# A change to a kernel

A Trainium2 kernel in Tile for eight cores. Each change is traced through the code before it is run; then its result is given, and at the end why.

## The reference

~~~python
import jax, jax.numpy as jnp
from jax import lax
import numpy as np
D_MODEL = 2048
BATCH = 1
SEQ = 256
DEPTH = 2
CHUNK = 64
N_MIXERS = 2
N_HEADS = 16
HEAD_DIM = D_MODEL // N_HEADS
Q_BLOCK = 128
SGU_CHUNK = 128
SGU_WIDTH = D_MODEL
SGU_GROUPS = 16
SGU_GROUP_DIM = SGU_WIDTH // SGU_GROUPS
D_FF = 4 * D_MODEL
N_FOX = (DEPTH + 1) // 2
N_SGU = DEPTH // 2
EPS = 1e-6
NEG_INF = -1e30
kernel_name = "fox_gmlp_interleaved_hybrid"
def rmsnorm(x, g):
    xf = x.astype(jnp.float32)
    y = xf * lax.rsqrt(jnp.mean(xf * xf, axis=-1, keepdims=True) + EPS)
    return (y * g.astype(jnp.float32)).astype(x.dtype)
def forgetting_attention(h, w_in, b_f, g_q, g_k, w_out):
    B, S, _ = h.shape
    proj = h @ w_in
    q, k, v, f_logit = jnp.split(proj, [D_MODEL, 2 * D_MODEL, 3 * D_MODEL], axis=-1)
    q = q.reshape(B, S, N_HEADS, HEAD_DIM)
    k = k.reshape(B, S, N_HEADS, HEAD_DIM)
    v = v.reshape(B, S, N_HEADS, HEAD_DIM)
    q = rmsnorm(q, g_q).astype(jnp.float32) * (HEAD_DIM ** -0.5)
    k = rmsnorm(k, g_k).astype(jnp.float32)
    log_f = jax.nn.log_sigmoid((f_logit + b_f).astype(jnp.float32))
    c = jnp.cumsum(log_f, axis=1).transpose(0, 2, 1)
    outs = []
    for i in range(S // Q_BLOCK):
        q0 = i * Q_BLOCK
        kend = q0 + Q_BLOCK
        qb = q[:, q0:kend]
        kb = k[:, :kend]
        vb = v[:, :kend]
        s = jnp.einsum('bqhd,bkhd->bhqk', qb, kb)
        s = s + (c[:, :, q0:kend, None] - c[:, :, None, :kend])
        q_pos = q0 + jnp.arange(Q_BLOCK)
        k_pos = jnp.arange(kend)
        mask = k_pos[None, :] <= q_pos[:, None]
        s = jnp.where(mask[None, None], s, NEG_INF)
        p = jax.nn.softmax(s, axis=-1)
        outs.append(jnp.einsum('bhqk,bkhd->bqhd', p.astype(vb.dtype), vb))
    o = jnp.concatenate(outs, axis=1).reshape(B, S, D_MODEL)
    return o @ w_out
def spatial_gating(h, w_in, b_in, g_v, w_s, b_s, w_out):
    B, S, _ = h.shape
    uv = jax.nn.gelu(h @ w_in + b_in)
    u, v = jnp.split(uv, 2, axis=-1)
    n_chunks = S // SGU_CHUNK
    v = v.reshape(B, n_chunks, SGU_CHUNK, SGU_GROUPS, SGU_GROUP_DIM)
    v = rmsnorm(v, g_v)
    tril = jnp.tril(jnp.ones((SGU_CHUNK, SGU_CHUNK), dtype=bool))
    w_causal = jnp.where(tril[None], w_s, jnp.zeros_like(w_s))
    mixed = jnp.einsum('gts,bnsgd->bntgd', w_causal, v)
    mixed = mixed + b_s.T[None, None, :, :, None]
    gated = u * mixed.reshape(B, S, SGU_WIDTH)
    return gated @ w_out
def squared_relu_mlp(h, w1, w2):
    a = jax.nn.relu(h @ w1)
    return (a * a) @ w2
def setup_float32(seed: int = 0) -> dict:
    key = jax.random.key(0)
    ks = jax.random.split(key, 20)
    f32 = jnp.float32
    d_in = D_MODEL ** -0.5
    x = jax.random.normal(ks[0], (BATCH, SEQ, D_MODEL), f32)
    g_mix = 1.0 + 0.05 * jax.random.normal(ks[1], (DEPTH, D_MODEL), f32)
    g_mlp = 1.0 + 0.05 * jax.random.normal(ks[2], (DEPTH, D_MODEL), f32)
    fox_w_in = d_in * jax.random.normal(ks[3], (N_FOX, D_MODEL, 3 * D_MODEL + N_HEADS), f32)
    fox_b_f = jnp.linspace(2.0, 6.0, N_HEADS, dtype=f32)[None, :] + 0.1 * jax.random.normal(ks[4], (N_FOX, N_HEADS), f32)
    fox_g_q = 1.0 + 0.05 * jax.random.normal(ks[5], (N_FOX, HEAD_DIM), f32)
    fox_g_k = 1.0 + 0.05 * jax.random.normal(ks[6], (N_FOX, HEAD_DIM), f32)
    fox_w_out = d_in * jax.random.normal(ks[7], (N_FOX, D_MODEL, D_MODEL), f32)
    sgu_w_in = d_in * jax.random.normal(ks[8], (N_SGU, D_MODEL, 2 * SGU_WIDTH), f32)
    sgu_b_in = 0.02 * jax.random.normal(ks[9], (N_SGU, 2 * SGU_WIDTH), f32)
    sgu_g_v = 1.0 + 0.05 * jax.random.normal(ks[10], (N_SGU, SGU_GROUPS, SGU_GROUP_DIM), f32)
    sgu_w_s = 0.5 * SGU_CHUNK ** -0.5 * jax.random.normal(ks[11], (N_SGU, SGU_GROUPS, SGU_CHUNK, SGU_CHUNK), f32)
    sgu_b_s = 1.0 + 0.1 * jax.random.normal(ks[12], (N_SGU, SGU_GROUPS, SGU_CHUNK), f32)
    sgu_w_out = SGU_WIDTH ** -0.5 * jax.random.normal(ks[13], (N_SGU, SGU_WIDTH, D_MODEL), f32)
    mlp_w1 = d_in * jax.random.normal(ks[14], (DEPTH, D_MODEL, D_FF), f32)
    mlp_w2 = 0.5 * D_FF ** -0.5 * jax.random.normal(ks[15], (DEPTH, D_FF, D_MODEL), f32)
    return {"x": x, "g_mix": g_mix, "g_mlp": g_mlp,
            "fox_w_in": fox_w_in, "fox_b_f": fox_b_f, "fox_g_q": fox_g_q, "fox_g_k": fox_g_k, "fox_w_out": fox_w_out,
            "sgu_w_in": sgu_w_in, "sgu_b_in": sgu_b_in, "sgu_g_v": sgu_g_v, "sgu_w_s": sgu_w_s, "sgu_b_s": sgu_b_s, "sgu_w_out": sgu_w_out,
            "mlp_w1": mlp_w1, "mlp_w2": mlp_w2}
def reference_float32(x, g_mix, g_mlp, fox_w_in, fox_b_f, fox_g_q, fox_g_k, fox_w_out,
              sgu_w_in, sgu_b_in, sgu_g_v, sgu_w_s, sgu_b_s, sgu_w_out, mlp_w1, mlp_w2):
    for i in range(DEPTH):
        h = rmsnorm(x, g_mix[i])
        j = i // N_MIXERS
        if i % N_MIXERS == 0:
            x = x + forgetting_attention(h, fox_w_in[j], fox_b_f[j], fox_g_q[j], fox_g_k[j], fox_w_out[j])
        else:
            x = x + spatial_gating(h, sgu_w_in[j], sgu_b_in[j], sgu_g_v[j], sgu_w_s[j], sgu_b_s[j], sgu_w_out[j])
        h = rmsnorm(x, g_mlp[i])
        x = x + squared_relu_mlp(h, mlp_w1[i], mlp_w2[i])
    return x
_drawn_inputs = setup_float32
def setup_float32(seed=0):
    import zlib
    import numpy as np
    out = dict(_drawn_inputs(seed))
    spreads = {}
    factors = {'fox_g_q': 3.941, 'fox_g_k': 4.481, 'sgu_b_in': 5.017, 'sgu_g_v': 6.966}
    for name, (base, spread) in spreads.items():
        noise = np.random.default_rng([zlib.crc32(name.encode()), seed]).standard_normal(out[name].shape)
        drawn = base * np.exp(spread * noise) if base else spread * noise
        out[name] = __import__('jax').numpy.asarray(drawn.astype(out[name].dtype))
    for name, factor in factors.items():
        out[name] = (out[name] * factor).astype(out[name].dtype)
    return out
def setup_inputs():
    return {k: jnp.asarray(v).astype(jnp.bfloat16) for k, v in setup_float32(0).items()}
def reference(**inputs):
    out = reference_float32(**{k: v.astype(jnp.float32) for k, v in inputs.items()})
    return jax.tree.map(lambda v: v.astype(jnp.bfloat16), out)
~~~

## The kernel

This version passes the check below. Parts that the changes do not touch are left out, as marked.

~~~python
import concourse.bass as bass
from concourse import mybir
from concourse.masks import make_identity
BF = mybir.dt.bfloat16
F32 = mybir.dt.float32
AF = mybir.ActivationFunctionType
OP = mybir.AluOpType
AX = mybir.AxisListType
RG = [list(range(8))]
ALL = ("core_a", "core_b", "hbm")
P = 128
D = 2048
KT = 16
EPS = 1e-6
NEG = -1e30
DEPTH_DMA = 4
def input_shard_spec():
    return {
        "g_mlp": (None, ALL),
        "fox_b_f": (None, ALL),
        "fox_w_out": (None, None, ALL),
        "sgu_g_v": (None, ALL, None),
        "sgu_w_s": (None, ALL, None, None),
        "sgu_b_s": (None, ALL, None),
        "sgu_w_out": (None, None, ALL),
        "mlp_w1": (None, None, ALL),
        "mlp_w2": (None, ALL, None),
    }
def kernel(tc, ins, outs):
    nc = tc.nc
    with (
        tc.sbuf_pool(name="cst", bufs=1) as cst,
        tc.sbuf_pool(name="wts", bufs=3) as wts,
        tc.sbuf_pool(name="wk", bufs=2) as wk,
        tc.psum_pool(name="acc", bufs=4) as accp,
        tc.psum_pool(name="wm", bufs=1) as wmp,
        tc.psum_pool(name="sm", bufs=3) as smp,
    ):
        def cb(shape, dt, name):
            return cst.tile(shape, dt, name=name)
        ORDER = ["o", "xg1", "a2a0", "xg2", "g", "xg3", "a2a1", "fin"]
        NQ = 4
        QW = 256 // NQ
        rbuf = [[cb([P, 8, 256], BF, f"r{i}_{c}") for i in range(3)] for c in range(2)]
        recv = {("fw", 0): cb([P, 8, 2 * KT], BF, "fw")[:]}
        for i, n in enumerate(ORDER):
            for c in range(2):
                t = rbuf[c][i % 3]
                recv[n, c] = t[:]
                if c == 1 and n in ("a2a1", "fin"):
                    del recv[n, c]
                    tq = t[:].rearrange("p a b -> p (a b)").rearrange("p (q s f) -> p q s f", q=NQ, s=8)
                    for q in range(NQ):
                        recv[f"{n}q{q}", c] = tq[:, q]
                if n.startswith("xg"):
                    recv["s" + n, c] = cb([P, 8, 2], BF, f"r_s{n}{c}")[:]
        dmas = []
        DEP = mybir.DependencyInfo(mybir.DependencyClass.Sync, mybir.DependencyReason.DATA)
        def chain(i, small=False):
            if len(dmas) >= DEPTH_DMA:
                tc.add_manual_dep(i.ins, dmas[-DEPTH_DMA].ins.name, DEP, reason="dma depth")
            if not small:
                dmas.append(i)
        x0 = ins["x"][0]
        rows0 = cb([KT, P], BF, "rows0")
        nc.scalar.dma_start(out=rows0[:], in_=ins["g_mix"][0].rearrange("(k p) -> k p", p=P))
        gqk_r = cb([1, 2, P], BF, "gqk_r")
        bf_b = cb([P, 2], BF, "bf_b")
        fwm = cb([P, 2, KT], BF, "fwm")
        xt = []
        for c in range(2):
            xt.append(wk.tile([P, D], BF, name=f"x{c}", tag="b4", bufs=5))
        def load_x(c):
            for h in range(2):
                chain(nc.sync.dma_start(out=xt[c][:, h * 1024:(h + 1) * 1024], in_=x0[c * P:(c + 1) * P, h * 1024:(h + 1) * 1024]))
        load_x(0)
        load_x(1)
        pid = nc.sync.partition_id()
        def group():
            t = wts.tile([P, 4, 4096], BF, name="w", tag="w")
            return t
        pending = []
        PUMP = {
            ("o", 0): 5, ("xg1", 0): 28, ("a2a0", 0): 3, ("xg2", 0): 11, ("g", 0): 4, ("xg3", 0): 1000,
        }
        def release(key, gate):
            pump(PUMP.get(key, 0), gate)
        def pump(n, gate=None):
            for _ in range(min(n, len(pending))):
                i = pending.pop(0)()
                if gate is not None:
                    tc.add_manual_dep(i.ins, gate.ins.name, DEP, reason="dma gate")
                gate = None
        def load_w(t, i, src, nsplit=4, extra=()):
            k, n = src.shape[1], src.shape[2]
            tv = t[:, i, :].rearrange("p (k n) -> p k n", k=k)
            st = k // nsplit
            def piece(j):
                d = nc.sync.dma_start(out=tv[:, j * st:(j + 1) * st, :], in_=src[:, j * st:(j + 1) * st, :])
                chain(d)
                if j < len(extra):
                    chain(nc.sync.dma_start(out=extra[j][0], in_=extra[j][1]), True)
                return d
            for j in range(nsplit):
                pending.append(lambda j=j: piece(j))
            return tv
        wqv = ins["fox_w_in"][0].rearrange("(k p) n -> p k n", p=P)
        g0 = group()
        NR = 8
        rows = cb([NR, P], BF, "rows")
        xs = cb([P, 2, 256], BF, "xs")
        extra = [
            [
                (fwm[:], ins["fox_w_in"][0, bass.ds(pid * 256, 256), 6144:6160].rearrange("(k p) n -> p k n", p=P)),
                (gqk_r[:, 0, :], ins["fox_g_q"][0].unsqueeze(0)),
                (gqk_r[:, 1, :], ins["fox_g_k"][0].unsqueeze(0)),
                (bf_b[:], ins["fox_b_f"][0].partition_broadcast(P)),
            ],
# ... lines 119 to 126 left out
        pump(16)
        ident = cb([P, P], BF, "ident")
        make_identity(nc, ident[:])
        ones1 = cb([P, 1], BF, "ones1")
        nc.vector.memset(ones1[:], 1.0)
# ... lines 132 to 139 left out
        ucum = cb([P, P], BF, "ucum")
        nc.gpsimd.affine_select(out=ucum[:], in_=ones[:], pattern=[[1, P]], compare_op=OP.is_ge, fill=0.0, base=0, channel_multiplier=-1)
        zer = cb([P, P], BF, "zer")
        nc.vector.memset(zer[:], 0.0)
        pidg = nc.gpsimd.partition_id()
        pidv = nc.vector.partition_id()
        mask = cb([P, P], BF, "mask")
        nc.gpsimd.affine_select(out=mask[:], in_=zer[:], pattern=[[-1, P]], compare_op=OP.is_ge, fill=NEG, base=0, channel_multiplier=1)
        rD = float(D) ** 0.5
        rH = float(P) ** 0.5
        wg_ps = wmp.tile([P, 3, P], F32, name="warm")
        warm_ps, gqk_ps = wg_ps[:, 0, :], wg_ps[:, 1:3, :]
        gt0 = cb([P, KT], F32, "gt0")
        gt = cb([P, NR], F32, "gt")
        gqk = cb([P, 2, P], F32, "gqk")
        def warm(n):
            for _ in range(n):
                nc.tensor.matmul(warm_ps, lhsT=ones[:], rhs=ones[:], start=True, stop=True)
        def setup_g0():
            t = smp.tile([P, KT], BF, name="sm_g0", tag="sm")
            nc.tensor.transpose(t[:], rows0[:], ident[0:KT, 0:KT])
            nc.vector.tensor_scalar(gt0[:], t[:], rD, None, OP.mult)
        def setup_gqk():
            nc.tensor.matmul(gqk_ps, lhsT=ones[0:1, :], rhs=gqk_r[:], start=True, stop=True)
            return gqk_ps
        def setup_gqk2(t):
            nc.vector.tensor_scalar(gqk[:, 0, :], t[:, 0, :], rH * float(P) ** -0.5, None, OP.mult)
            nc.vector.tensor_scalar(gqk[:, 1, :], t[:, 1, :], rH, None, OP.mult)
        def setup_gt():
            t = smp.tile([P, NR], BF, name="sm_gt", tag="sm")
            nc.tensor.transpose(t[:], rows[:], ident[0:NR, 0:NR])
            nc.vector.tensor_scalar(gt[:, 0:6], t[:, 0:6], rD, None, OP.mult)
            nc.vector.tensor_copy(gt[:, 6:8], t[:, 6:8])
# ... lines 173 to 181 left out
        def load_mlp(l):
            v1 = ins["mlp_w1"][l].rearrange("(k p) n -> p k n", p=P)
            v2 = ins["mlp_w2"][l].rearrange("(k p) n -> p k n", p=P)
            ga = group()
            a = [load_w(ga, t, v1[:, :, t * 256:(t + 1) * 256]) for t in range(4)]
            gb = group()
            b = [load_w(gb, t, v2[:, :, t * 512:(t + 1) * 512]) for t in range(4)]
            bv = gb[:].rearrange("p t (k d f) -> p t k d f", k=8, d=2)
            return a, b, bv
        gvb = cb([P, 2, P], F32, "gvb")
        wsT = cb([P, 2, P], BF, "wsT")
        def setup_sgu():
            nc.vector.tensor_scalar(gvb[:], gv_b[:], rH, None, OP.mult)
            wsT_ps = smp.tile([P, 2, P], BF, name="sm_ws", tag="sm")
            for g in range(2):
                nc.tensor.transpose(wsT_ps[:, g, :], ws[:, g, :], ident[:])
            nc.vector.tensor_copy(wsT[:], wsT_ps[:])
            for g in range(2):
                nc.gpsimd.affine_select(out=wsT[:, g, :], in_=wsT[:, g, :], pattern=[[1, P]], compare_op=OP.is_ge, fill=0.0, base=0, channel_multiplier=-1)
# ... lines 201 to 203 left out
        w_si = [None, None]
# ... lines 205 to 214 left out
        with tc.collective(replica_groups=RG, shared_outs=all_recv, sems=len(recv)) as cc:
            sem = {k: cc.sems[i] for i, k in enumerate(recv)}
            def exchange(key, src):
                dst = recv[key]
                if key[0].startswith("a2a"):
                    n = cc.remote_dma_broadcast_einops(dst, src, remote_sem=sem[key], rearrange="R p S f -> S p R f")
                else:
                    n = cc.remote_dma_broadcast_einops(dst, src, remote_sem=sem[key], repeat="R p f -> S p R f")
                cc.wait_inc(sem[key], n, acquire=[dst])
                return dst
            def copy_xs(c):
                nc.gpsimd.tensor_copy(xs[:, c, :], xt[c][:, bass.ds(pidg * 256, 256)])
            def stage_res(c):
                t = smp.tile([P, 2, P], BF, name="sm_xr", tag="sm")
                for j in range(2):
                    nc.tensor.transpose(t[:, j, :], xs[:, c, j * P:(j + 1) * P], ident[:])
                hi = wk.tile([P, 2, P], BF, name=f"hi{c}")
                nc.scalar.copy(hi[:], t[:])
                res[c] = [hi]
            def mean_sq(ss, name):
                e = wk.tile([P, 1], F32, name="e" + name)
                nc.vector.tensor_scalar(e[:], ss, D * EPS, None, OP.add)
                return e
            def rsqrt(x, name, n=1):
                r = wk.tile([P, n], F32, name=name)
                nc.gpsimd.tensor_tensor(r[:], x, mhalf[:, 0:n], OP.pow)
                return r
            bulk = []
            busy = []
            R = {}
            def add(g):
                bulk.append(g)
                return g
            def fill(us, w=0.0):
                if busy:
                    return
                busy.append(1)
                while us > 0 and bulk:
                    t = next(bulk[0], None)
                    if t is None:
                        bulk.pop(0)
                    else:
                        us -= t
                busy.pop()
                warm(int(min(us, w) / 0.066))
            def until(g):
                while g in bulk:
                    fill(0.001)
            def run(g):
                for _ in g:
                    pass
            def stage_xs(c):
                ss2 = wk.tile([P, 2], F32, name="ss2")
                junk = wk.tile([P, 2, 1024], BF, name="junk", tag="b4", bufs=5)
                R["ss2", c] = ss2
                for h in range(2):
                    xh = xt[c][:, h * 1024:(h + 1) * 1024]
                    nc.scalar.activation(junk[:, h, :], xh, AF.Square, accum_out=ss2[:, h:h + 1])
            def stage_e(c):
                e = wk.tile([P, 1], F32, name="e0")
                nc.vector.scalar_tensor_tensor(e[:], R["ss2", c][:, 0:1], D * EPS, R["ss2", c][:, 1:2], OP.add, OP.add)
                R["e", c] = e
                R["rs", c] = rsqrt(e[:], "rs0")
                pe = wk.tile([P, 1], F32, name="pe")
                nc.vector.tensor_scalar(pe[:], e[:], P * EPS, None, OP.mult)
                R["pe", c] = pe
            def stage_x(c, nw=0):
                xgT = wk.tile([P, KT, P], BF, name="xgT", tag="b4", bufs=5)
                R["x", c] = xgT
                for b in range(4):
                    t = smp.tile([P, 4, P], BF, name="sm_xt", tag="sm")
                    for j in range(4):
                        k = b * 4 + j
                        nc.tensor.transpose(t[:, j, :], xt[c][:, k * P:(k + 1) * P], ident[:])
                    nc.vector.tensor_tensor(xgT[:, b * 4:b * 4 + 4, :], t[:], gt0[:, b * 4:b * 4 + 4].unsqueeze(2).to_broadcast([P, 4, P]), OP.mult)
                    warm(nw)
                    yield 0.27
            def mm_x(o, xgT, w, t=0.131, nw=0):
                for k in range(KT):
                    nc.tensor.matmul(o, lhsT=xgT[:, k, :], rhs=w[:, k, :], start=(k == 0), stop=(k == KT - 1))
                    if k % 4 == 3:
                        warm(nw)
                    if k < KT - 1:
                        yield t
            z = wk.tile([P, 2, 2], F32, name="z")
            def stage_z(c):
                ps = smp.tile([P, KT], F32, name="sm_z", tag="sm")
                run(mm_x(ps[:], R["x", c], R["fw"]))
                nc.vector.scalar_tensor_tensor(z[:, c, :], ps[:, bass.ds(pidv * 2, 2)], R["rs", c][:], bf_b[:], OP.mult, OP.add)
            def stage_gate_a():
                az = wk.tile([P, 2, 2], F32, name="az")
                nc.vector.scalar_tensor_tensor(az[:], z[:], -1.0, z[:], OP.mult, OP.min)
                mz = wk.tile([P, 2, 2], F32, name="mz")
                nc.vector.tensor_scalar(mz[:], z[:], -1.0, 0.0, OP.mult, OP.max)
                ez = wk.tile([P, 4], F32, name="ez")
                nc.gpsimd.tensor_tensor(ez[:], euler[:], az[:].rearrange("p a b -> p (a b)"), OP.pow)
                R["g"] = (mz, ez)
            def stage_gate_b():
                mz, ez = R["g"]
                lz = wk.tile([P, 2, 2], F32, name="lz")
                nc.scalar.activation(lz[:].rearrange("p a b -> p (a b)"), ez[:], AF.Ln, bias=1.0)
                R["g"] = (mz, lz)
            def stage_sp():
                mz, az = R["g"]
                sp = wk.tile([P, 2, 2], F32, name="sp")
                nc.vector.tensor_tensor(sp[:], mz[:], az[:], OP.add)
                nc.vector.tensor_copy(sp_all[:, :, :, 0], sp[:])
                nc.vector.tensor_tensor(sp_all[:, :, :, 1], sp[:], sp_all[:, :, :, 0], OP.subtract)
            def dummy_exp():
                dm = wk.tile([P, 1], F32, name="dm")
                nc.scalar.activation(dm[:], R["g"][1][:, 0, 0:1], AF.Exp, scale=-1.0)
            def stage_bias(c):
                s = accp.tile([P, 2, 256], F32, name="acc_s", tag="acc")
                for h in range(2):
                    nc.tensor.matmul(s[:, h, c * P:(c + 1) * P], lhsT=ident[:], rhs=mask[:], start=(h == 0), stop=False, skip_group_check=True)
                    for cs in range(c + 1):
                        for part in range(2):
                            l = sp_all[:, cs, h, part:part + 1].to_broadcast([P, P])
                            nc.tensor.matmul(s[:, h, cs * P:(cs + 1) * P], lhsT=l, rhs=ucum[:], start=False, stop=False, skip_group_check=True)
                            if cs < c:
                                nc.tensor.matmul(s[:, h, c * P:(c + 1) * P], lhsT=l, rhs=ones[:], start=False, stop=False, skip_group_check=True)
                return s
            def stage_q(c, i, nw=0):
                ps = accp.tile([P, 2, P], F32, name="acc_qk", tag="acc")
                R["qkp", c, i] = ps
                yield from mm_x(ps[:], R["x", c], w_qkv[i], nw=nw)
                yield 0.131
            def chain_sq(c, i):
                ps = R["qkp", c, i]
                sq = wk.tile([P, 2, P], F32, name="sq")
                s2 = wk.tile([P, 2], F32, name="s2")
                for h in range(2):
                    nc.scalar.activation(sq[:, h, :], ps[:, h, :], AF.Square, accum_out=s2[:, h:h + 1])
                R["s2", c, i] = s2
            def chain_pow(c, i):
                t2 = wk.tile([P, 2], F32, name="t2")
                nc.vector.tensor_scalar(t2[:], R["s2", c, i][:], R["pe", c][:], None, OP.add)
                R["sc2", c, i] = rsqrt(t2[:], "sc2", 2)
                zg = wk.tile([P, 2, P], F32, name="zg")
                nc.vector.tensor_tensor(zg[:], R["qkp", c, i][:], gqk[:, i:i + 1, :].to_broadcast([P, 2, P]), OP.mult)
                R["zg", c, i] = zg
            def chain_mul(c, i):
                qk = wk.tile([P, 2, P], BF, name=f"qk{i}")
                nc.vector.tensor_tensor(qk[:], R["zg", c, i][:], R["sc2", c, i][:].unsqueeze(2).to_broadcast([P, 2, P]), OP.mult)
                R["qk", c, i] = qk
            def stage_qT(c, i):
                qk = R["qk", c, i]
                tp = smp.tile([P, 2, P], BF, name="sm_qkT", tag="sm")
                for h in range(2):
                    nc.tensor.transpose(tp[:, h, :], qk[:, h, :], ident[:])
                if i == 0:
                    qT = wk.tile([P, 2, P], BF, name="qT")
                    nc.vector.tensor_copy(qT[:], tp[:])
                    return qT
                nc.vector.tensor_copy(kT[:, :, c * P:(c + 1) * P], tp[:])
            def stage_v(c, nw=0):
                ps = accp.tile([P, 256], F32, name="acc_v", tag="acc")
                yield from mm_x(ps[:], R["x", c], w_qkv[2], nw=nw)
                nc.scalar.activation(v_all[:, c, :], ps[:], AF.Copy, scale=R["rs", c][:])
                yield 0.131
            def attn_scores(c, qT, s):
                nk = (c + 1) * P
                for h in range(2):
                    nc.tensor.matmul(s[:, h, 0:nk], lhsT=qT[:, h, :], rhs=kT[:, h, 0:nk], start=False, stop=(h == 1), skip_group_check=True)
                nm = wk.tile([P, 2], F32, name="nm")
                nc.vector.tensor_reduce(nm[:], s[:, :, 0:nk], AX.X, OP.max, negate=True)
                p = wk.tile([P, 2, 256], BF, name="p")
                l = wk.tile([P, 2], F32, name="l")
                for h in range(2):
                    nc.scalar.activation(p[:, h, 0:nk], s[:, h, 0:nk], AF.Exp, bias=nm[:, h:h + 1], accum_out=l[:, h:h + 1])
                R["p", c] = (p, l)
            def attn_norm(c):
                p, l = R["p", c]
                nk = (c + 1) * P
                rl = wk.tile([P, 2], F32, name="rl")
                nc.vector.reciprocal(rl[:], l[:])
                for h in range(2):
                    nc.vector.tensor_scalar(p[:, h, 0:nk], p[:, h, 0:nk], rl[:, h:h + 1], None, OP.mult)
                R["p", c] = p
            def attn_pT(c, dve=False):
                p = R["p", c]
                pt = smp.tile([P, 2, 2, P], BF, name="sm_pT", tag="sm")
                for h in range(2):
                    for b in range(c + 1):
                        nc.tensor.transpose(pt[:, h, b, :], p[:, h, b * P:(b + 1) * P], ident[:])
                pT = wk.tile([P, 2, 2, P], BF, name="pT")
                i = (nc.vector.tensor_copy if dve else nc.scalar.copy)(pT[:, :, 0:c + 1, :], pt[:, :, 0:c + 1, :])
                R["pT", c] = pT
                return i
            def attn_o(c):
                pT = R["pT", c]
                o = smp.tile([P, 2, P], F32, name="sm_o", tag="sm")
                for h in range(2):
                    for b in range(c + 1):
                        i = nc.tensor.matmul(o[:, h, :], lhsT=v_all[:, b, h * P:(h + 1) * P], rhs=pT[:, h, b, :], start=(b == 0), stop=(b == c))
                release(("o", c), i)
                oT = wk.tile([P, 256], BF, name="oT")
                nc.scalar.copy(oT[:], o[:].rearrange("p a b -> p (a b)"))
                r = exchange(("o", c), oT[:])
                if c == 1:
                    gl = wk.tile([P, 1], F32, name="gl")
                    nc.scalar.activation(gl[:], oT[:, 0:1], AF.Gelu_apprx_tanh)
                return r
            def open_res(c, name):
                ps = smp.tile([P, 2, P], F32, name=name, tag="sm")
                for i, part in enumerate(res[c]):
                    nc.tensor.matmul(ps[:], lhsT=ident[:], rhs=part[:], start=(i == 0), stop=False, skip_group_check=True)
                return ps
            def post(c, ps, gcol, key, f):
                pay = wk.tile([P, 2, P], BF, name="pay")
                nc.vector.tensor_tensor(pay[:], ps[:], gt[:, gcol:gcol + 2].unsqueeze(2).to_broadcast([P, 2, P]), OP.mult)
                r = exchange((key, c), pay[:].rearrange("p a b -> p (a b)"))
                sqx = wk.tile([P, 2, P], BF, name="sqx")
                nc.scalar.activation(sqx[:], ps[:], AF.Square)
                hi = wk.tile([P, 2, P], BF, name=f"hi{c}")
                lo = wk.tile([P, 2, P], BF, name=f"lo{c}")
                f()
                st = smp.tile([P, 1], F32, name="sm_st", tag="sm")
                for j in range(2):
                    i = nc.tensor.matmul(st[:], lhsT=sqx[:, j, :], rhs=ones1[:], start=(j == 0), stop=(j == 1))
                if key != "xg1":
                    release((key, c), i)
                sth = wk.tile([P, 2], BF, name="sth")
                nc.vector.tensor_copy(sth[:, 0:1], st[:])
                nc.vector.tensor_tensor(sth[:, 1:2], st[:], sth[:, 0:1], OP.subtract)
                rst = exchange(("s" + key, c), sth[:])
                nc.scalar.copy(hi[:], ps[:])
                nc.vector.tensor_tensor(lo[:], ps[:], hi[:], OP.subtract)
                res[c] = [hi, lo]
                R[key, c] = (r, rst)
            def gathered_ss(r, name):
                ss = wk.tile([P, 1], F32, name=name)
                nc.vector.tensor_reduce(ss[:], r, AX.XY, OP.add)
                return ss
            def xk(r, k):
                return r[:, k // 2, (k % 2) * P:(k % 2) * P + P]
            def stage_proj(c, r, w, gcol, key, f):
                ps = open_res(c, "sm_pr")
                for j in range(2):
                    for k in range(KT):
                        i = nc.tensor.matmul(ps[:, j, :], lhsT=w[:, k, j * P:(j + 1) * P], rhs=xk(r, k), start=False, stop=(j == 1 and k == KT - 1), skip_group_check=True)
                if key == "xg1":
                    release((key, c), i)
                post(c, ps, gcol, key, f)
            def mlp1(c, l, key, ts=range(4)):
                w1 = w_mlp[l][0]
                r = R[key, c][0]
                if 0 in ts:
                    R["a", c] = wk.tile([P, 8, P], BF, name="aT")
                aT = R["a", c]
                for t in ts:
                    ps = accp.tile([P, 2, P], F32, name="acc_h", tag="acc")
                    for j in range(2):
                        for k in range(KT):
                            nc.tensor.matmul(ps[:, j, :], lhsT=w1[t][:, k, j * P:(j + 1) * P], rhs=xk(r, k), start=(k == 0), stop=(k == KT - 1))
                            if not (j == 1 and k == KT - 1):
                                yield 0.066
                    rl = wk.tile([P, 2, P], F32, name="relu")
                    nc.scalar.activation(rl[:], ps[:], AF.Relu)
                    nc.vector.tensor_tensor(aT[:, 2 * t:2 * t + 2, :], rl[:], rl[:], OP.mult)
                    yield 0.066
            def mlp2(c, l, key):
                w2 = w_mlp[l][1]
                aT = R["a", c]
                part = wk.tile([P, 8, 256], BF, name="part", tag="b4", bufs=5)
                rsq = wk.tile([P, 1], F32, name="rsq")
                for t in range(4):
                    for u in range(2 if t == 3 else 1):
                        n = 256 if t == 3 else 512
                        ps = accp.tile([P, n], F32, name="acc_y", tag="acc")
                        for h in range(8):
                            i = nc.tensor.matmul(ps[:], lhsT=aT[:, h, :], rhs=w2[t][:, h, u * n:(u + 1) * n], start=(h == 0), stop=(h == 7))
                            if u == 1 and h == 7:
                                release(("a2a%d" % l, c), i)
                            if h < 7:
                                yield 0.263 * n / 512
                        if t == 0:
                            ss = gathered_ss(R[key, c][1], "ssm")
                            e = mean_sq(ss[:], "em")
                            nc.vector.reciprocal(rsq[:], e[:])
                        o = part[:, 2 * t + u:2 * t + u + n // 256, :].rearrange("p a b -> p (a b)")
                        if t < 3 or u == 1:
                            nc.scalar.activation(o, ps[:], AF.Copy, scale=rsq[:])
                        else:
                            nc.vector.tensor_scalar(o, ps[:], rsq[:], None, OP.mult)
                        if u == 1:
                            R["p", c] = exchange(("a2a%d" % l, c), part[:])
                        yield 0.263 * n / 512
            def mlp2_q(c, l, key, q):
                w2 = w_mlp[l][2]
                aT = R["a", c]
                if q == 0:
                    rsq = wk.tile([P, 1], F32, name="rsq")
                    ss = gathered_ss(R[key, c][1], "ssm")
                    e = mean_sq(ss[:], "em")
                    nc.vector.reciprocal(rsq[:], e[:])
                    R["rsq", c] = rsq
                    R["part", c] = wk.tile([P, NQ, 8, QW], BF, name="part", tag="b4", bufs=5)
                rsq = R["rsq", c]
                part = R["part", c]
                last = q == NQ - 1
                nt = 2 if last else 4
                for u in range(4 // nt):
                    ps = accp.tile([P, nt * 2 * QW], F32, name="acc_y", tag="acc")
                    for h in range(8):
                        nc.tensor.matmul(ps[:], lhsT=aT[:, h, :], rhs=w2[:, u * nt:(u + 1) * nt, h, :, q * QW:(q + 1) * QW], start=(h == 0), stop=(h == 7))
                        if h < 7:
                            yield 0.263 * nt / 4
                    o = part[:, q, u * nt * 2:(u + 1) * nt * 2, :].rearrange("p a b -> p (a b)")
                    if u == 1 or q % 2 == 0:
                        nc.scalar.activation(o, ps[:], AF.Copy, scale=rsq[:])
                    else:
                        nc.vector.tensor_scalar(o, ps[:], rsq[:], None, OP.mult)
                    if u == 4 // nt - 1:
                        R["p", c, q] = exchange((f"a2a{l}q{q}", c), part[:, q])
                    yield 0.263 * nt / 4
            def final_q(c, q):
                r = R["p", c, q]
                ps = smp.tile([P, QW], F32, name="sm_f", tag="sm")
                j, o = divmod(q * QW, P)
                for n, part in enumerate(res[c]):
                    nc.tensor.matmul(ps[:], lhsT=part[:, j, :], rhs=ident[:, o:o + QW], start=(n == 0), stop=False)
                for s in range(8):
                    nc.tensor.matmul(ps[:], lhsT=ident[:], rhs=r[:, s, :], start=False, stop=(s == 7))
                o = wk.tile([P, QW], BF, name="ofq")
                if q % 2:
                    nc.scalar.copy(o[:], ps[:])
                else:
                    nc.vector.tensor_copy(o[:], ps[:])
                f = exchange((f"finq{q}", c), o[:])
                nc.sync.dma_start(out=outs[0][0, c * P:(c + 1) * P, :].rearrange("p (a b) -> p a b", a=8)[:, :, q * QW:(q + 1) * QW], in_=f)
            def stage_red(c, gcol, key, f):
                r = R["p", c]
                ps = open_res(c, "sm_rd")
                for j in range(2):
                    for s in range(8):
                        i = nc.tensor.matmul(ps[:, j, :], lhsT=r[:, s, j * P:(j + 1) * P], rhs=ident[:], start=False, stop=(j == 1 and s == 7), skip_group_check=True)
                post(c, ps, gcol, key, f)
            def sgu_in(c):
                r, rst = R["xg2", c]
                ss = gathered_ss(rst, "sss")
                rs = rsqrt(mean_sq(ss[:], "es")[:], "rss")
                h = wk.tile([P, 2, 256], F32, name="h")
                uv = wk.tile([P, 2, 256], F32, name="uv")
                R["uv", c] = uv
                for i in (1, 0):
                    ps = accp.tile([P, 256], F32, name="acc_uv", tag="acc")
                    for k in range(KT):
                        nc.tensor.matmul(ps[:], lhsT=xk(r, k), rhs=w_si[i][:, k, :], start=(k == 0), stop=(k == KT - 1))
                        if k < KT - 1:
                            yield 0.131
                    nc.vector.scalar_tensor_tensor(h[:, i, :], ps[:], rs[:], bin_b[:, i, :], OP.mult, OP.add)
                    nc.scalar.activation(uv[:, i, :], h[:, i, :], AF.Gelu_apprx_tanh)
                    if i == 1:
                        sv = wk.tile([P, 2], F32, name="sv")
                        vs = wk.tile([P, 2, P], F32, name="vs")
                        for g in range(2):
                            vg = uv[:, 1, g * P:(g + 1) * P]
                            nc.vector.scalar_tensor_tensor(vs[:, g, :], vg, 1.0, vg, OP.mult, OP.mult, accum_out=sv[:, g:g + 1])
                        tv = wk.tile([P, 2], F32, name="tv")
                        nc.vector.tensor_scalar(tv[:], sv[:], P * EPS, None, OP.add)
                        rv = rsqrt(tv[:], "rv", 2)
                    else:
                        vn = wk.tile([P, 2, P], BF, name="vn")
                        R["vn", c] = vn
                        for g in range(2):
                            nc.vector.scalar_tensor_tensor(vn[:, g, :], uv[:, 1, g * P:(g + 1) * P], rv[:, g:g + 1], gvb[:, g, :], OP.mult, OP.mult)
                    yield 0.131
            def sgu_mix(c):
                vn, uv = R["vn", c], R["uv", c]
                mx = smp.tile([P, 2, P], F32, name="sm_mx", tag="sm")
                gated = wk.tile([P, 2, P], BF, name="gated")
                R["gated", c] = gated
                for g in range(2):
                    nc.tensor.matmul(mx[:, g, :], lhsT=wsT[:, g, :], rhs=vn[:, g, :], start=True, stop=True)
                for g in range(2):
                    nc.vector.scalar_tensor_tensor(gated[:, g, :], mx[:, g, :], gt[:, 6 + g:7 + g], uv[:, 0, g * P:(g + 1) * P], OP.add, OP.mult)
            def sgu_out(c):
                gated = R["gated", c]
                tp = smp.tile([P, 2, P], BF, name="sm_gT", tag="sm")
                for g in range(2):
                    i = nc.tensor.transpose(tp[:, g, :], gated[:, g, :], ident[:])
                release(("g", c), i)
                gT = wk.tile([P, 256], BF, name="gT")
                nc.vector.tensor_copy(gT[:], tp[:].rearrange("p a b -> p (a b)"))
                R["g", c] = exchange(("g", c), gT[:])
            def stage_final(c):
                r = R["p", c]
                sm = wk.tile([P, 256], F32, name="fsum")
                nc.vector.tensor_reduce(sm[:], r.rearrange("p s f -> p f s"), AX.X, OP.add)
                ps = smp.tile([P, 256], F32, name="sm_f", tag="sm")
                for j in range(2):
                    for n, part in enumerate(res[c]):
                        nc.tensor.matmul(ps[:, j * P:(j + 1) * P], lhsT=part[:, j, :], rhs=ident[:], start=(j == 0 and n == 0), stop=(j == 1 and n == 1), skip_group_check=True)
                o = wk.tile([P, 256], BF, name="of")
                nc.vector.tensor_tensor(o[:], ps[:], sm[:], OP.add)
                f = exchange(("fin", c), o[:])
                nc.sync.dma_start(out=outs[0][0, c * P:(c + 1) * P, :].rearrange("p (a b) -> p a b", a=8), in_=f)
            def f(us, w=0.0):
                return lambda: fill(us, w)
            with tc.manual_schedule(engines={mybir.EngineType.PE, mybir.EngineType.Activation, mybir.EngineType.DVE, mybir.EngineType.Pool, mybir.EngineType.SP}):
                fwa = exchange(("fw", 0), fwm[:].rearrange("p a b -> p (a b)"))
                R["fw"] = fwa.rearrange("p r (a b) -> p (r a) b", b=KT)
                warm(22)
                stage_xs(0)
# ... lines 620 to 622 left out
                def step(g, n):
                    for _ in range(n):
                        next(g, None)
                qa = stage_q(0, 0)
                xb = stage_x(1)
# ... lines 628 to 657 left out
                add(qb)
                fill(1.2)
                chain_mul(0, 1)
                stage_qT(0, 1)
                va = stage_v(0)
                bulk.insert(0, va)
                fill(0.4)
                attn_scores(0, qTa, sa)
                until(va)
                attn_norm(0)
                copy_xs(0)
                copy_xs(1)
                attn_pT(0, True)
                fill(0.4)
                oa = attn_o(0)
                until(qb)
# ... lines 674 to 684 left out
                def b_out():
                    qTb = stage_qT(1, 0)
                    sb = stage_bias(1)
                    stage_qT(1, 1)
                    add(vb)
                    fill(0.4)
                    attn_scores(1, qTb, sb)
                    attn_norm(1)
                    until(vb)
                    stage_res(1)
                stage_proj(0, oa, w_fo, 0, "xg1", b_out)
                ma = add(mlp1(0, 0, "xg1", (0, 1)))
                fill(1.0)
                attn_pT(1)
                fill(0.6)
                ob = attn_o(1)
                until(ma)
                add(mlp1(0, 0, "xg1", (2, 3)))
                stage_proj(1, ob, w_fo, 0, "xg1", f(1.2))
                add(mlp1(1, 0, "xg1", (0, 1)))
                m0a = add(mlp2(0, 0, "xg1"))
                until(m0a)
                def middle(c, l, d=0.0):
                    fill(2.8 + d)
                    stage_red(c, 2, "xg2", f(1.2))
                    fill(1.5 + d)
                    if c == 0:
                        setup_sgu()
                    run(sgu_in(c))
                    fill(1.4)
                    sgu_mix(c)
                    fill(0.9)
                    sgu_out(c)
                    fill(2.8 + d)
                    stage_proj(c, R["g", c], w_so, 4, "xg3", f(1.2))
                    fill(1.5)
                add(mlp1(1, 0, "xg1", (2, 3)))
                m0b = add(mlp2(1, 0, "xg1"))
                middle(0, 0)
                until(m0b)
                add(mlp1(0, 1, "xg3"))
                m1a = add(mlp2(0, 1, "xg3"))
                middle(1, 0, 0.9)
                until(m1a)
                add(mlp1(1, 1, "xg3"))
                for q in range(NQ):
                    add(mlp2_q(1, 1, "xg3", q))
                fill(4.4)
                stage_final(0)
                while len(bulk) > NQ - 1:
                    until(bulk[0])
                for q in range(NQ):
                    fill(2.1)
                    final_q(1, q)
~~~

## The check

Each version is built for the chip and then run in the instruction-level simulator with its race detector on. The run must end, and the outputs must be finite and agree with the reference within bounds. A version can fail by a data race, a semaphore race, a deadlock, NaN or inf, wrong values, a read of memory that it has not written, or a refusal by the build. The simulator fills memory that was never written with NaN and refuses most reads of bytes that still belong to an earlier tile. Tile gives a tile its slot at its first write; tiles of one tag take their slots in the order in which the code first writes them, while other ready work may be reordered; a deadlock over slots is found when the kernel is built. The race detector takes semaphore waits and drains, with what follows from them, as order. Queue order serves between TensorE's matmuls and transposes, except in the row-tile case below; on another engine it does not order a compute instruction's write after an earlier compute instruction's read, whatever the distance. It also counts as data races, when nothing orders them, two engines on one PSUM bank and 32-partition quadrant, reads included; two matmuls from different row tiles of one tiling mode into one bank and quadrant; and two Pool instructions in which different Q7 cores both read or both write the same 16 partitions, the cores being counted from each operand's start partition. A wait on an engine's compute instruction covers its earlier compute instructions. Most reads of SBUF or PSUM bytes last written under another tensor's name are refused, padding included.

## Change 1, to the kernel above

~~~diff
--- before.py
+++ after.py
@@ -53,6 +53,10 @@
                     for q in range(NQ):
                         recv[f"{n}q{q}", c] = tq[:, q]
                 if n.startswith("xg"):
+                    del recv[n, c]
+                    th = t[:].rearrange("p a b -> p (a b)").rearrange("p (j s f) -> p j s f", j=2, s=8)
+                    for j in range(2):
+                        recv[f"{n}h{j}", c] = th[:, j]
                     recv["s" + n, c] = cb([P, 8, 2], BF, f"r_s{n}{c}")[:]
         dmas = []
         DEP = mybir.DependencyInfo(mybir.DependencyClass.Sync, mybir.DependencyReason.DATA)
@@ -415,19 +419,19 @@
                     gl = wk.tile([P, 1], F32, name="gl")
                     nc.scalar.activation(gl[:], oT[:, 0:1], AF.Gelu_apprx_tanh)
                 return r
-            def open_res(c, name):
-                ps = smp.tile([P, 2, P], F32, name=name, tag="sm")
+            def open_res(c, j, name):
+                ps = smp.tile([P, P], F32, name=name, tag="sm")
                 for i, part in enumerate(res[c]):
-                    nc.tensor.matmul(ps[:], lhsT=ident[:], rhs=part[:], start=(i == 0), stop=False, skip_group_check=True)
+                    nc.tensor.matmul(ps[:], lhsT=ident[:], rhs=part[:, j, :], start=(i == 0), stop=False)
                 return ps
-            def post(c, ps, gcol, key, f):
-                pay = wk.tile([P, 2, P], BF, name="pay")
-                nc.vector.tensor_tensor(pay[:], ps[:], gt[:, gcol:gcol + 2].unsqueeze(2).to_broadcast([P, 2, P]), OP.mult)
-                r = exchange((key, c), pay[:].rearrange("p a b -> p (a b)"))
+            def post_half(c, j, ps, gcol, key):
+                pay = wk.tile([P, P], BF, name=f"pay{j}")
+                nc.vector.tensor_scalar(pay[:], ps[:], gt[:, gcol + j:gcol + j + 1], None, OP.mult)
+                return exchange((f"{key}h{j}", c), pay[:])
+            def post(c, ps, r, key, f):
                 sqx = wk.tile([P, 2, P], BF, name="sqx")
-                nc.scalar.activation(sqx[:], ps[:], AF.Square)
-                hi = wk.tile([P, 2, P], BF, name=f"hi{c}")
-                lo = wk.tile([P, 2, P], BF, name=f"lo{c}")
+                for j in range(2):
+                    nc.scalar.activation(sqx[:, j, :], ps[j][:], AF.Square)
                 f()
                 st = smp.tile([P, 1], F32, name="sm_st", tag="sm")
                 for j in range(2):
@@ -438,8 +442,11 @@
                 nc.vector.tensor_copy(sth[:, 0:1], st[:])
                 nc.vector.tensor_tensor(sth[:, 1:2], st[:], sth[:, 0:1], OP.subtract)
                 rst = exchange(("s" + key, c), sth[:])
-                nc.scalar.copy(hi[:], ps[:])
-                nc.vector.tensor_tensor(lo[:], ps[:], hi[:], OP.subtract)
+                hi = wk.tile([P, 2, P], BF, name=f"hi{c}")
+                lo = wk.tile([P, 2, P], BF, name=f"lo{c}")
+                for j in range(2):
+                    nc.scalar.copy(hi[:, j, :], ps[j][:])
+                    nc.vector.tensor_tensor(lo[:, j, :], ps[j][:], hi[:, j, :], OP.subtract)
                 res[c] = [hi, lo]
                 R[key, c] = (r, rst)
             def gathered_ss(r, name):
@@ -447,15 +454,21 @@
                 nc.vector.tensor_reduce(ss[:], r, AX.XY, OP.add)
                 return ss
             def xk(r, k):
+                if type(r) is list:
+                    return r[k % 2][:, k // 2, :]
                 return r[:, k // 2, (k % 2) * P:(k % 2) * P + P]
+            HALVES = [list(range(0, KT, 2)), list(range(1, KT, 2))]
             def stage_proj(c, r, w, gcol, key, f):
-                ps = open_res(c, "sm_pr")
+                pss, rr = [], []
                 for j in range(2):
+                    ps = open_res(c, j, "sm_pr")
                     for k in range(KT):
-                        i = nc.tensor.matmul(ps[:, j, :], lhsT=w[:, k, j * P:(j + 1) * P], rhs=xk(r, k), start=False, stop=(j == 1 and k == KT - 1), skip_group_check=True)
+                        i = nc.tensor.matmul(ps[:], lhsT=w[:, k, j * P:(j + 1) * P], rhs=xk(r, k), start=False, stop=(k == KT - 1))
+                    pss.append(ps)
+                    rr.append(post_half(c, j, ps, gcol, key))
                 if key == "xg1":
                     release((key, c), i)
-                post(c, ps, gcol, key, f)
+                post(c, pss, rr, key, f)
             def mlp1(c, l, key, ts=range(4)):
                 w1 = w_mlp[l][0]
                 r = R[key, c][0]
@@ -464,11 +477,16 @@
                 aT = R["a", c]
                 for t in ts:
                     ps = accp.tile([P, 2, P], F32, name="acc_h", tag="acc")
-                    for j in range(2):
-                        for k in range(KT):
-                            nc.tensor.matmul(ps[:, j, :], lhsT=w1[t][:, k, j * P:(j + 1) * P], rhs=xk(r, k), start=(k == 0), stop=(k == KT - 1))
-                            if not (j == 1 and k == KT - 1):
-                                yield 0.066
+                    if t == 0:
+                        order = [(j, k) for hk in HALVES for j in range(2) for k in hk]
+                    else:
+                        order = [(j, k) for j in range(2) for k in range(KT)]
+                    for n, (j, k) in enumerate(order):
+                        first = [x for x in order if x[0] == j][0] == (j, k)
+                        last = [x for x in order if x[0] == j][-1] == (j, k)
+                        nc.tensor.matmul(ps[:, j, :], lhsT=w1[t][:, k, j * P:(j + 1) * P], rhs=xk(r, k), start=first, stop=last, skip_group_check=True)
+                        if n < 2 * KT - 1:
+                            yield 0.066
                     rl = wk.tile([P, 2, P], F32, name="relu")
                     nc.scalar.activation(rl[:], ps[:], AF.Relu)
                     nc.vector.tensor_tensor(aT[:, 2 * t:2 * t + 2, :], rl[:], rl[:], OP.mult)
@@ -545,11 +563,14 @@
                 nc.sync.dma_start(out=outs[0][0, c * P:(c + 1) * P, :].rearrange("p (a b) -> p a b", a=8)[:, :, q * QW:(q + 1) * QW], in_=f)
             def stage_red(c, gcol, key, f):
                 r = R["p", c]
-                ps = open_res(c, "sm_rd")
+                pss, rr = [], []
                 for j in range(2):
-                    for s in range(8):
-                        i = nc.tensor.matmul(ps[:, j, :], lhsT=r[:, s, j * P:(j + 1) * P], rhs=ident[:], start=False, stop=(j == 1 and s == 7), skip_group_check=True)
-                post(c, ps, gcol, key, f)
+                    ps = open_res(c, j, "sm_rd")
+                    for q in range(8):
+                        nc.tensor.matmul(ps[:], lhsT=r[:, q, j * P:(j + 1) * P], rhs=ident[:], start=False, stop=(q == 7))
+                    pss.append(ps)
+                    rr.append(post_half(c, j, ps, gcol, key))
+                post(c, pss, rr, key, f)
             def sgu_in(c):
                 r, rst = R["xg2", c]
                 ss = gathered_ss(rst, "sss")
@@ -559,9 +580,9 @@
                 R["uv", c] = uv
                 for i in (1, 0):
                     ps = accp.tile([P, 256], F32, name="acc_uv", tag="acc")
-                    for k in range(KT):
-                        nc.tensor.matmul(ps[:], lhsT=xk(r, k), rhs=w_si[i][:, k, :], start=(k == 0), stop=(k == KT - 1))
-                        if k < KT - 1:
+                    for n, k in enumerate(HALVES[0] + HALVES[1]):
+                        nc.tensor.matmul(ps[:], lhsT=xk(r, k), rhs=w_si[i][:, k, :], start=(n == 0), stop=(n == KT - 1))
+                        if n < KT - 1:
                             yield 0.131
                     nc.vector.scalar_tensor_tensor(h[:, i, :], ps[:], rs[:], bin_b[:, i, :], OP.mult, OP.add)
                     nc.scalar.activation(uv[:, i, :], h[:, i, :], AF.Gelu_apprx_tanh)
@@ -706,10 +727,10 @@
                 until(m0a)
                 def middle(c, l, d=0.0):
                     fill(2.8 + d)
-                    stage_red(c, 2, "xg2", f(1.2))
-                    fill(1.5 + d)
                     if c == 0:
                         setup_sgu()
+                    stage_red(c, 2, "xg2", f(1.2))
+                    fill(0.3 + d)
                     run(sgu_in(c))
                     fill(1.4)
                     sgu_mix(c)
@@ -717,7 +738,7 @@
                     sgu_out(c)
                     fill(2.8 + d)
                     stage_proj(c, R["g", c], w_so, 4, "xg3", f(1.2))
-                    fill(1.5)
+                    fill(0.3)
                 add(mlp1(1, 0, "xg1", (2, 3)))
                 m0b = add(mlp2(1, 0, "xg1"))
                 middle(0, 0)
~~~

### Trace

1. Hunks in order.
   - `recv`: each `xg*` key loses its [P,8,256] view and gains `h0`/`h1` views of [P,8,128], so there are six more keys and six more semaphores.
   - `open_res`: one [P,P] F32 tile per half, tag "sm".
   - `post_half`: new tiles `pay0`/`pay1`, one exchange each. `post`: takes lists and does Square, hi and lo per half.
   - `xk`: accepts a list. `HALVES` is new.
   - `stage_proj`, `stage_red`: two PSUM tiles, one exchange after each half.
   - `mlp1`: for t == 0 the (j, k) order is interleaved, with `skip_group_check=True` added.
   - `sgu_in`: k runs evens, then odds.
   - `middle`: `setup_sgu` moves ahead of `stage_red`; two fills become shorter.

2. Receive views. A partition row holds 8*256 = 2048 bf16. With j=2, s=8, f=128, h0 takes elements 0..1023 and h1 takes 1024..2047: disjoint, exact cover. `xk` on the list reads `r[k % 2][:, k // 2, :]`. For k=0 that is half 0, rank 0; for k=7, half 1, rank 3; for k=15, half 1, rank 7. The old read was rank k//2, columns (k%2)*128 onward, the same data, because `pay{j}` carries feature half j. Indices agree. `R[key, c][0]` is consumed only by `mlp1` and `sgu_in`, both through `xk`.

3. Semaphore count. Before: 1 (fw) + 16 - 2 + 8 (quarters) + 6 (s keys) = 29. Now 35, with `sems=len(recv)` following. The Trainium skill gives 256 per core. Each half has its own semaphore, so two halves in flight cannot fill one another's count. The definition of `all_recv` is among lines left out.

4. Can a half land in a remote buffer that is still being read? `xg2h0` goes to `rbuf[c][0]`, which held "o". Its sender has accumulated all eight a2a0 slots for j=0, so each peer has sent a2a0, which follows that peer's `stage_proj` reads of "o" on TensorE. `xg3h0` goes to index 2, which held a2a0. It needs g from every peer, and a peer sends g after `sgu_in`, whose odd k need that peer's own half 1, sent after its j=1 reads of a2a0. `g` over index 1 needs both xg2 halves, and the peer finished `mlp1` on xg1 before a2a0. `a2a1` over index 0 follows xg3, which follows the peer's g. No unordered overwrite appears.

5. Do two held "sm" tiles starve the three slots? In `stage_proj(0, ...)` the two `sm_pr` tiles stay alive through `f()`, until hi and lo. Inside `b_out` come `sm_qkT`, `sm_qkT`, `sm_xr`, then `sm_st`, each emptied by one copy before the next is needed. The passing code with one tile held already placed three more inside `b_out`; strict rotation would have sent `sm_xr` to the held slot, so slots come from those that are free. One free slot serves all four in sequence: `sm_qkT` is copied by VectorE, `sm_xr` by ScalarE. These copies do not wait for hi or lo. In the other calls `fill` runs `mlp1` and `mlp2`, which use "acc". No cycle is found.

6. PSUM collisions in the post path. `pay0` (VectorE) and Square (ScalarE) both read `ps[0]`, and Tile serializes accesses by two engines to one bank of a tensor. `ps[0]` and `ps[1]` are separate padded tiles in different banks, so TensorE filling half 1 does not meet VectorE reading half 0. The scalar `gt[:, gcol+j:gcol+j+1]` is [P,1] F32 beside one PSUM tensor input, which is legal.

7. Accumulation in `open_res` plus loop. Per half: `start=(i == 0)` on the identity matmul, then all others `start=False`, in a tile alone in its bank. One group per bank, so the sums are right. `stage_red` renames its counter to q, and each half reads slots 0..7. In `sgu_in` one group runs over n = 0..15, k = 0,2,..,14,1,..,15, with start at n=0 and stop at n=15. That is sound too.

8. `mlp1` with t == 0. The tile is `accp.tile([P, 2, P], F32, name="acc_h", tag="acc")`: 2*128*4 = 1024 bytes per partition, so j=0 (columns 0..127) and j=1 (columns 128..255) share one 2 KiB bank and all four quadrants. The order is `[(j, k) for hk in HALVES for j in range(2) for k in hk]`:
   - n=0: (0,0), first=True, start. Bits of the bank are cleared, then set on columns 0..127.
   - n=1..7: (0,2)..(0,14), start=False, accumulated.
   - n=8: (1,0), first=True, because it is the first entry with j=1. start again.
   - n=9..15: (1,2)..(1,14), accumulated.
   - n=16: (0,1), start=False.
   - n=17..23: rest of the odds for j=0, the last being (0,15).
   - n=24..31: (1,1)..(1,15), start=False.

   Does the start at n=8 disturb group j=0, which is still open? The Trainium skill's PSUM page states that a `first_mm` matmul clears the written-bits over the whole bank on the quadrants it writes, leaving the data. So after n=8 columns 0..127 hold the even-k sum with clear bits. At n=16 (0,1) finds the bits clear and overwrites. The even half of the sum is lost; n=17..23 add onto the odd terms alone. Columns 128..255 are not hurt: nothing starts after n=8, so n=24 accumulates.

   The former order finished all 16 k of j=0 before j=1 started, so the clear then hit a completed sum. `skip_group_check=True` silences the group check on these matmuls, so no refusal is expected.

9. Size of the error. For t=0, `aT[:, 0, :]` comes from eight of the sixteen contraction tiles, on every core, for both chunks and both layers: one eighth of the 8192 hidden units are squared relus of a half sum. For roughly unit pre-activations, the MLP contribution has variance near 0.25*1.5 = 0.375; an eighth mostly wrong gives an error around 0.2 rms per layer against an output of a few units. That is several percent or more, far over bf16 rounding. The overwritten values are ordinary finite matmul products, so no NaN arises.

10. Remaining places. `setup_sgu` ahead of `stage_red` takes one "sm" slot, freed by a VectorE copy; `ws` and `gv_b` loads lie in lines left out. Shorter fills only shift generator steps, and `until(m0b)` and `until(m1a)` still drain before the next use. Moving `hi`/`lo` creation later does not change their first writes.

11. Weighing. The buffer views, peer ordering and "sm" slots hold on the printed lines. The fault at step 8 is certain on any schedule, because TensorE matmuls run in program order. Forecast: the build and run end, and the comparison finds finite wrong values.

Verdict before the run: it gives wrong values (chance of passing: 3 in 100).

### Result

The version gave wrong values.

~~~text
AssertionError: relative error 1.568479e-01 > 2e-2
assert 0.15684785242572383 < 0.02
~~~

## Trying a fix

Step 8 already found it. The relative error 1.568479e-01 against the bound 2e-2 matches a lost even-k sum: for `t == 0`, `start=first` fires at (1, 0) while group j=0 of `acc_h` is open in the same bank. The tile needs one start, on its first matmul.

~~~diff
--- before.py
+++ after.py
@@ -483,7 +483,5 @@
                         order = [(j, k) for j in range(2) for k in range(KT)]
                     for n, (j, k) in enumerate(order):
-                        first = [x for x in order if x[0] == j][0] == (j, k)
-                        last = [x for x in order if x[0] == j][-1] == (j, k)
-                        nc.tensor.matmul(ps[:, j, :], lhsT=w1[t][:, k, j * P:(j + 1) * P], rhs=xk(r, k), start=first, stop=last, skip_group_check=True)
+                        nc.tensor.matmul(ps[:, j, :], lhsT=w1[t][:, k, j * P:(j + 1) * P], rhs=xk(r, k), start=(n == 0), stop=(n == 2 * KT - 1), skip_group_check=True)
                         if n < 2 * KT - 1:
                             yield 0.066
~~~

The start at n=0 clears the bits of the whole bank. At n=8, (1, 0) finds columns 128..255 clear and overwrites them, while columns 0..127 keep their bits, so n=16 adds to the even sum. `stage_bias` already relies on this idiom. Tiles, slots, semaphores and the order of matmuls stay the same. The remaining risk is a fault elsewhere that the large error hid, though the other changed groups each have a bank alone. Chance of passing: 94 in 100.

The patched version passed the check.

The pass confirms the cause: one start for each `acc_h` bank cures the fault, though the patched version was not run on a chip. The patch adds no order and gives up nothing of the change: both halves still share a tile and the even k still come first. Another place to mend is the tile itself, one bank for each half as in `open_res`. The moved `setup_sgu` and the shorter fills were not tested alone.

## Why change 1 failed

The deciding rule is in the Trainium skill's PSUM page: a matmul with start clears the written-bits of the whole bank on the quadrants it writes and leaves the data, and a later matmul without start overwrites where the bit is clear. Before the change all 16 k of j=0 came before j=1, so the clear met a finished sum. The same page reports the lost partial sum as measured on trn2, with no error raised, so a chip would be harmed.

The trace in hindsight. The verdict was right, and steps 8 and 9 decided it: the overwritten even sum, and finite values well outside the bound. The size in step 9 was an estimate.

One detail of step 5 is false: `sm_st` is written in `post` after `f()`, not inside `b_out`, and two VectorE instructions read it, not one copy. Its conclusion stands. It argued from how slots seem to be chosen, an inference about the builder; both versions built and ran to the comparison, so three "sm" slots suffice.

The 29 keys that become 35 hold on a recount. Steps 3 and 10 rightly noted that `all_recv` and the `ws` and `gv_b` loads rest on left-out lines.

To carry over. When a change interleaves two accumulation groups that share a PSUM bank and quadrant, list every matmul with start in issue order and check that none falls after the other group's first matmul and before its last. A group that has no start of its own needs its bits clear, as after an earlier start in that bank and quadrant, or, on trn2, zeros in its region, as after a VectorE memset to 0.0.
